# Two attention layers, an attention and state-space block, and an MLP

A Trainium2 kernel in raw Bass, and a series of changes to it. Each change is traced through the code, then its result is given.

The sync engine streams weight chunks into the four-slot ring `raw`; ACT rounds each chunk into `w_hi`, DVE forms the remainder `w_lo`, and PE multiplies both parts into one of two halves of `pg`. Each `unit` ends with an ACT and a DVE evacuation, or a nop in place of one, counted on `out_a` and `out_v`, which start with a credit of two, so that PE reuses a half only after its earlier evacuation. Attention heads and scan groups are hosted between the chunks of these units, using the four banks of `pa` and steps on Pool, ACT and DVE. `Marks` computes the count that each wait needs, including counts carried around the loops. Further order comes from named marks through `wait` and `last`, and from `fence`, which makes engines wait for full counts.

## The inputs

The reference program's inputs, by name, type and shape:

~~~text
x: float32 [1, 256, 2048]
norm_g: float32 [2, 2048]
w_in: float32 [2, 2048, 6208]
diff_lambda: float32 [2, 4, 64]
diff_subln_g: float32 [2, 128]
rel_bias_table: float32 [32, 8]
mla_q_norm_g: float32 [2, 512]
w_uq: float32 [2, 512, 1536]
mla_kv_norm_g: float32 [2, 512]
w_ukv: float32 [2, 512, 2048]
w_out: float32 [2, 2048, 2048]
final_norm_g: float32 [2048]
norm_mix_pre_2: float32 [1, 2048]
w_in_2: float32 [1, 2048, 12320]
conv_w_2: float32 [1, 4, 4096]
conv_b_2: float32 [1, 4096]
dt_bias_2: float32 [1, 32]
a_log_2: float32 [1, 32]
d_skip_2: float32 [1, 32]
ssm_norm_w_2: float32 [1, 2048]
w_out_2: float32 [1, 4096, 2048]
norm_mix_post_2: float32 [1, 2048]
norm_mlp_pre_2: float32 [1, 2048]
w_up_2: float32 [1, 2048, 8192]
w_down_2: float32 [1, 8192, 2048]
norm_mlp_post_2: float32 [1, 2048]
~~~

## The kernel

This version passes the check below. Parts that the changes do not touch are left out, as marked.

~~~python
import math
from contextlib import ExitStack, contextmanager
import concourse.bass as bass
from concourse import mybir
F32 = mybir.dt.float32
F32R = mybir.dt.float32r
ALU = mybir.AluOpType
ACT = mybir.ActivationFunctionType
ET = mybir.EngineType
AX = mybir.AxisListType
P = 128
D = 2048
S = 256
T = S // P
DEPTH = 2
UNIT = 512
KC = 2
CHUNK = KC * UNIT
RING = 4
KT = D // P
UC = KT // KC
EPS = 1e-6
NEG = -1e30
CREDIT = 512
DH, DQK, DV = 8, 64, 128
MH, NOPE, ROPE, MV = 8, 128, 64, 128
QR = KVR = 512
W_IN = 6208
SH, SG, HPG, SN = 32, 8, 4, 128
HD = 64
AH, AD = 16, 128
W_IN2 = 12320
XBC = 4096
FF = 8192
LAYER_CHUNKS = 12 * UC + 2 + 7 * 2 + 4 * UC
GT = UNIT // P
GROUPS = FF // UNIT
GROUP2_CHUNKS = 2 * (UC + D // UNIT * (GT // KC))
C_G, C_QG, C_KVG, C_SUB, C_LAM, C_INIT = 0, 16, 20, 24, 152, 408
C_N = 410
B_PRE, B_MLP, B_SSM, B_CW, B_CB, B_DTB, B_AL, B_DS = 0, 16, 32, 48, 176, 208, 240, 272
B_N = 304
class Mark:
    def __init__(self, sem, n, frames):
        self.sem, self.n, self.frames = sem, n, frames
class Marks:
    def __init__(self, nc, plan):
# ... lines 48 to 51 left out
        self.handle = {}
    def add(self, name, handle, start=0):
        self.handle[name], self.count[name] = handle, start
    def stride(self, frame, sem):
        return self.plan.get((frame, sem), 0)
    @contextmanager
    def loop(self, name, n, carry=()):
        for eng, names in carry:
            for m in names:
                if m in self.named:
                    self.wait(eng, self.named[m])
        start = dict(self.count)
        with self.nc.Fori(0, n, engines=(ET.PE, ET.Activation, ET.DVE, ET.Pool)) as i:
            frame = {"name": name, "var": i, "n": n, "live": True, "marks": {}}
            self.stack.append(frame)
            yield i
            self.stack.pop()
            frame["live"] = False
        for s in self.count:
            self.plan[(name, s)] = self.count[s] - start[s]
            self.count[s] = start[s] + n * (self.count[s] - start[s])
        for k, m in frame["marks"].items():
            self.plan[(name, "last", k)] = (m.sem, m.n)
    def done(self, ins, sem, name=None, by=1):
        ins.then_inc(self.handle[sem], by)
        self.count[sem] += by
        return self.keep(name, Mark(sem, self.count[sem], list(self.stack)))
    def keep(self, name, m):
        if name:
            self.named[name] = m
            for f in self.stack:
                f["marks"][name] = m
        return m
    def value(self, sem, n, frames, back=None):
        v = n
        for f in frames:
# ... lines 88 to 96 left out
        return v
    def wait_value(self, eng, sem, v, alone=True):
        self.eng[eng].wait_ge(self.handle[sem], v)
        if alone and not isinstance(v, int):
            self.eng[eng].sem_inc(self.handle["holder_" + eng])
    def wait(self, eng, m):
        if m is not None:
            self.wait_value(eng, m.sem, self.value(m.sem, m.n, m.frames))
    def wait_last(self, eng, name):
        if not self.stack:
# ... lines 107 to 113 left out
        sem, n = last
        self.wait_value(eng, sem, self.value(sem, n, list(self.stack), back=f))
def build(nc, plan, x, layer_c, w_in, w_uq, w_ukv, w_out, rel_table, block_c, rows_c, w_in_2,
          w_out_2, w_up, w_down, c_ident, c_tri, c_mask, c_bucket, c_rope, out):
    with ExitStack() as ctx:
        def sb(name, shape, dt=F32):
            return ctx.enter_context(nc.sbuf_tensor(name, shape, dt))
        def sem(name):
            return ctx.enter_context(nc.semaphore(name))
        M = Marks(nc, plan)
        pe, act, dve, pool, sp = nc.tensor, nc.scalar, nc.vector, nc.gpsimd, nc.sync
        wait, done, last, keep = M.wait, M.done, M.wait_last, M.keep
        raw = sb("raw", [P, RING, CHUNK])
        w_hi = sb("w_hi", [P, RING, CHUNK], F32R)
# ... lines 128 to 140 left out
        ARENA = 21 * 1024
        arena = sb("arena", [P, ARENA])
        stat = sb("stat", [P, 128])
        def cut(at, *shape):
            n = 1
            for v in shape:
                n *= v
            assert at + n <= ARENA, (at, n)
            ap = arena[:, at:at + n]
            if len(shape) == 2:
                return ap.rearrange("p (a b) -> p a b", b=shape[1])
            if len(shape) == 3:
                return ap.rearrange("p (a b c) -> p a b c", b=shape[1], c=shape[2])
            return ap
        pg = ctx.enter_context(nc.psum_tensor("pg", [P, 2, 2, 512], F32))
        pa = ctx.enter_context(nc.psum_tensor("pa", [P, 4, 512], F32))
        bias_dram = nc.dram_tensor("bias_scratch", (P, DH, 512), F32, kind="Internal").ap()
# ... lines 158 to 168 left out
        M.add("out_a", sem("out_a"), 2)
        M.add("out_v", sem("out_v"), 2)
        act.sem_inc(M.handle["out_a"], 2)
        dve.sem_inc(M.handle["out_v"], 2)
        for n in ("ld_x", "ld_table", "ld_const", "ld_layer", "ld_bias"):
            M.add(n, sem(n))
        vec_out = sem("vec_out")
        stored = sem("stored")
        def here(name):
            return M.value(name, M.count[name], M.stack)
        def stream():
            c = [0]
            def load(src, n, k, base):
                s = c[0] % RING
                num = base + c[0]
                M.wait_value("sp", "split", num + 1)
                dst = raw[:, s, 0:k * n].rearrange("p (k n) -> p k n", k=k)
                sp.dma_start(dst, src.rearrange("(k p) n -> p k n", p=P)).then_inc(landed[s], 32)
                c[0] += 1
            def units(w, col, n, base, chunks=UC):
                c0 = c[0]
                with sp.Fori(0, n) as u:
                    for j in range(chunks):
                        load(w[j * KC * P:(j + 1) * KC * P, bass.ds(u * UNIT + col, UNIT)], UNIT, KC,
                             base + u * chunks)
                assert chunks % RING == 0
                c[0] = c0 + n * chunks
            with sp.Fori(0, DEPTH) as l:
                lb = l * LAYER_CHUNKS
                win = w_in[bass.ds(l * D, D), :]
                units(win, 0, 8, lb)
                for j in range(2):
                    load(win[j * D // 2:(j + 1) * D // 2, W_IN - MH * MV - ROPE:W_IN - MH * MV],
                         ROPE, KT // 2, lb)
                units(win, 8 * UNIT, 2, lb)
                units(win, W_IN - MH * MV, 2, lb)
                uq = w_uq[bass.ds(l * QR, QR), :].rearrange("k (h c) -> k h c", h=MH)
                ukv = w_ukv[bass.ds(l * KVR, KVR), :].rearrange("k (h c) -> k h c", h=MH)
                def low_rank(w, c0, cn, h0, hn):
                    for j in range(2):
                        s = c[0] % RING
                        M.wait_value("sp", "split", lb + c[0] + 1)
                        for k in range(KC):
                            dst = raw[:, s, k * UNIT:(k + 1) * UNIT].rearrange("p (h c) -> p h c", h=hn)
# ... lines 213 to 236 left out
            def down(g, base):
                c0 = c[0]
                with sp.Fori(0, D // UNIT // 2) as u:
                    for j in range(RING):
                        e, k = j // (GT // KC), j % (GT // KC)
                        load(w_down[bass.ds(g + k * KC * P, KC * P),
                                    bass.ds(u * (2 * UNIT) + e * UNIT, UNIT)], UNIT, KC, base + u * RING)
                c[0] = c0 + D // UNIT * (GT // KC)
# ... lines 245 to 265 left out
        def split_next():
            s = M.count["rounded"] % RING
            M.count[f"landed{s}"] += 32
            M.wait_value("act", f"landed{s}", here(f"landed{s}"), alone=False)
            if chunk_no[0]:
                M.wait_value("act", "used", here("used"), alone=False)
            done(act.copy(w_hi[:, s, :], raw[:, s, :]), "rounded")
            M.wait_value("dve", "rounded", here("rounded"), alone=False)
            done(dve.tensor_tensor(w_lo[:, s, :], raw[:, s, :], w_hi[:, s, :].bitcast(F32),
                                   ALU.subtract), "split")
        hosted = {"at": 0, "steps": {}}
        def host(steps):
            hosted["at"], hosted["steps"] = 0, steps
            for f in steps.get(-1, ()):
                f()
        def multiply(emit):
            s = M.count["used"] % RING
            M.wait_value("pe", "split", here("used") + RING + 1, alone=False)
            done(emit(s), "used")
            chunk_no[0] += 1
# ... lines 286 to 288 left out
            hosted["at"] += 1
        def column_chunk(s, k0, par, first, final, a0):
            ins = None
            for kk in range(KC):
# ... lines 293 to 301 left out
            return ins
        def narrow_chunk(s, k0, par, first, final, n, kc):
            ins = None
            for kk in range(kc):
# ... lines 306 to 310 left out
            return ins
        def row_chunk(s, k0, par, first, final, a0, act_hi=None, act_lo=None, n=UNIT, kc=KC):
            ins = None
            for kk in range(kc):
# ... lines 315 to 322 left out
            return ins
        def unit(kind, evac, chunks=UC, a0=0, n=UNIT, kc=KC, hi=None, lo=None, after=None):
            par = M.count["unit"] % 2
            M.wait_value("pe", "out_a", here("unit") + 1)
            M.wait_value("pe", "out_v", here("unit") + 1)
            for j in range(chunks):
                if kind == "col":
                    def emit(s):
                        return column_chunk(s, j * kc, par, j == 0, j == chunks - 1, a0)
                elif kind == "narrow":
                    def emit(s):
                        return narrow_chunk(s, j * kc, par, j == 0, j == chunks - 1, n, kc)
                else:
                    def emit(s):
                        return row_chunk(s, j * kc, par, j == 0, j == chunks - 1, a0, hi, lo, n, kc)
                multiply(emit)
            M.count["unit"] += 1
            complete = Mark("used", M.count["used"], list(M.stack))
            wait("act", complete)
            wait("dve", complete)
            a, v = evac(par)
            done(v, "out_v")
            done(a or after(), "out_a")
        def copy_rows(dst):
            def evac(par):
                return (act.copy(dst(0), pg[:, par, 0, :]), dve.tensor_copy(dst(1), pg[:, par, 1, :]))
            return evac
        def copy_cols(dst):
            def evac(par):
                return (act.copy(dst(0), pg[:, par, 0, :].rearrange("p (f s) -> p f s", f=2)),
                        dve.tensor_copy(dst(1), pg[:, par, 1, :].rearrange("p (f s) -> p f s", f=2)))
            return evac
        def fence(engines=("pe", "act", "dve", "pool"), on=("pe", "act", "dve", "pool"), gemm=True):
            for e in engines:
                for o in on + (("used", "out_a", "out_v") if gemm else ()):
                    M.wait_value(e, o, here(o))
        def rstd(ss, dst, width):
            n = ss.shape[1]
            m = done(dve.tensor_scalar(ss, ss, 1.0 / width, EPS, ALU.mult, ALU.add), "dve")
            wait("pool", m)
            return done(pool.tensor_tensor(dst, ss, cvals[:, 1:2].to_broadcast([P, n]), ALU.pow), "pool")
        def transposer(src, a0, gain=None, diag=None, banks=(0, 1, 2, 3), free=None):
            def turn(kp):
                b = banks[kp % len(banks)]
                last("pe", f"bank{b}")
                for kk in range(2):
                    for t in range(T):
                        k = 2 * kp + kk
                        o = pa[:, b, kk * S + t * P:kk * S + (t + 1) * P]
                        if diag is None:
                            ins = pe.transpose(o, src(t)[:, k * P:(k + 1) * P], ident[:, :])
                        else:
                            ins = pe.matmul(o, src(t)[:, k * P:(k + 1) * P], diag(t), start=True,
                                            stop=True)
                m = done(ins, "pe")
                wait("act", m)
                wait("dve", m)
                if free:
                    free(kp)
                if gain is None:
                    dst_h = a_hi[:, a0 + 2 * kp:a0 + 2 * kp + 2, :]
                    dst_l = a_lo[:, a0 + 2 * kp:a0 + 2 * kp + 2, :]
                    ps = pa[:, b, :].rearrange("p (k s) -> p k s", k=2)
                    h = done(act.copy(dst_h, ps), "act")
                    wait("dve", h)
                    return done(dve.tensor_tensor(dst_l, ps, dst_h.bitcast(F32), ALU.subtract), "dve",
                                f"bank{b}")
                for kk in range(2):
                    k = 2 * kp + kk
                    h = done(act.activation(a_hi[:, a0 + k, :], pa[:, b, kk * S:(kk + 1) * S], ACT.Copy,
                                            scale=gain[:, k:k + 1]), "act")
                wait("dve", h)
                for kk in range(2):
                    k = 2 * kp + kk
                    m = done(dve.scalar_tensor_tensor(a_lo[:, a0 + k, :], pa[:, b, kk * S:(kk + 1) * S],
                                                      gain[:, k:k + 1], a_hi[:, a0 + k, :].bitcast(F32),
                                                      ALU.mult, ALU.subtract), "dve", f"bank{b}")
                return m
            return turn
        def feed(turn, n, ahead=3):
            marks = {}
            def bring(kp):
                marks[kp] = turn(kp)
            steps = {k: [] for k in range(-1, n)}
            for kp in range(n):
                steps[max(kp - ahead, -1)].append(lambda kp=kp: bring(kp))
            for kp in range(n):
                steps[kp - 1].append(lambda kp=kp: wait("pe", marks[kp]))
            return steps
        def square_sums(srcs, tmps, ss):
# ... lines 413 to 419 left out
        parts = stat[:, 0:2 * T * 2].rearrange("p (t i) -> p t i", t=T)
        def square_part(srcs, tmps, i):
            M.wait_value("act", "out_v", here("out_v"))
            for t in range(T):
                m = done(act.activation(tmps[t], srcs[t], ACT.Square, accum_out=parts[:, t, i:i + 1]), "act",
                         "parts")
            return m
        def sum_parts():
            last("dve", "parts")
            two = stat[:, 12:16].rearrange("p (t i) -> p t i", t=T)
            ss = stat[:, 8:10].rearrange("p (t i) -> p t i", t=T)
            wait("dve", done(dve.tensor_tensor(two, parts[:, :, 0:2], parts[:, :, 2:4], ALU.add), "dve"))
            wait("dve", done(dve.tensor_tensor(ss, two[:, :, 0:1], two[:, :, 1:2], ALU.add), "dve"))
            return stat[:, 8:10]
        def diag_of(ready, n=T):
# ... lines 435 to 438 left out
            return m
        def norm_diag(srcs, tmps, width):
            n = len(srcs)
            for m in square_sums(srcs, tmps, stat[:, 32:32 + n]):
                wait("dve", m)
            wait("pe", diag_of(rstd(stat[:, 32:32 + n], stat[:, 40:40 + n], width), n))
        def scaled_halves(ops, tmps):
            done(dve.memset(parts, 0.0), "dve", "parts")
            for t in range(T):
                for i in range(1 + t):
                    n = D // (1 + t)
                    cols = slice(i * n, (i + 1) * n)
                    m = done(ops(t, cols), "dve")
                    last("act", "parts")
                    wait("act", m)
                    done(act.activation(tmps[t][:, cols], xres[:, t, cols], ACT.Square,
                                        accum_out=parts[:, t, i:i + 1]), "act", "parts")
            wait("pe", diag_of(rstd(sum_parts(), stat[:, 40:42], D)))
        ROWS = ((0, P, P), (P, 3 * P, 0))
        def head(e, stage, score, maps, mask, scale, weights, pt, v, finish, turned=None, dest=None):
            base = 64 + 32 * e
            n = 2 * maps
            ot = pa[:, 1, 0:S] if maps == 1 else pa[:, 3, S:2 * S]
            mx, neg, den, rec = (stat[:, base + n * i:base + n * (i + 1)] for i in range(4))
            box = {}
            def stage_step():
                last("pool", "scored")
                last("pool", "maxed")
                box["staged"] = stage()
            def score_step():
                wait("pe", box["staged"])
                last("pe", "maxed")
                m = done(score(), "pe", "scored")
# ... lines 472 to 490 left out
            def turn_step():
                wait("pe", box["weighed"])
                last("pe", "pt_copied")
                for b in range(3):
# ... lines 495 to 500 left out
            def apply_step():
                wait("pe", box["pt"])
                last("pe", "finished")
                if maps == 2:
# ... lines 505 to 507 left out
                pe.matmul(o[:, 1, :], pt[:, P:2 * P], v(0), start=True, stop=False)
                m = done(pe.matmul(o[:, 1, :], pt[:, 2 * P:3 * P], v(1), start=False, stop=True), "pe",
                         "applied")
                if turned is not None:
                    last("dve", "out_turned")
                box["finished"] = keep("finished", finish(e, o, rec, m, box["rec"]))
            def move_step():
                wait("pe", box["finished"])
                last("pe", "moved")
                for t in range(T):
                    ins = pe.transpose(ot[:, t * P:(t + 1) * P], turned[:, t, :], ident[:, :])
                m = done(ins, "pe", "out_turned")
                wait("act", m)
                m = done(act.copy(dest[0], ot), "act")
                wait("dve", m)
                done(dve.tensor_tensor(dest[1], ot, dest[0].bitcast(F32), ALU.subtract),
                     "dve", "moved")
            return stage_step, score_step, turn_step, apply_step, move_step
        def schedule(heads, at):
            steps = {-1: [heads[0][0]]}
            for i, (h, when) in enumerate(zip(heads, at)):
                for rank, slot in enumerate(when, 1):
                    fs = steps.setdefault(slot, [])
                    fs.append(h[rank])
                    if rank == 1 and i + 1 < len(heads):
                        fs.append(heads[i + 1][0])
            return steps
        def flat(ap):
            return ap.rearrange("p a s -> p (a s)")
# ... lines 537 to 545 left out
        for dst, src in ((bucket[0:33, :], c_bucket), (table[0:32, :], rel_table)):
            act.dma_start(dst, src).then_inc(M.handle["ld_table"], 16)
        M.count["ld_table"] = 2 * 16
        sp.dma_start(ident[:, :], c_ident).then_inc(M.handle["ld_x"], 16)
        for t in range(T):
            sp.dma_start(xres[:, t, :], x[t * P:(t + 1) * P, :]).then_inc(M.handle["ld_x"], 16)
        M.count["ld_x"] = 3 * 16
        for dst, src in ((tri[:, :], c_tri), (masks[:, :, :], c_mask), (bc[:, :], block_c),
                         (rope[:, :, :, :], c_rope)):
            act.dma_start(dst, src).then_inc(M.handle["ld_const"], 16)
        M.count["ld_const"] = 4 * 16
        done(dve.memset(cvals[:, 1:2], -0.5), "dve")
        m_tab = done(dve.memset(table[32:33, :], 1.0), "dve")
        done(dve.memset(ones[:, :], 1.0), "dve")
        M.wait_value("pe", "ld_table", M.count["ld_table"])
        wait("pe", m_tab)
        vmarks = {}
        for h in range(DH):
            if h >= 4:
                wait("pe", vmarks[h - 4])
            m = done(pe.matmul(pa[:, h % 4, :], table[0:33, h:h + 1].to_broadcast([33, P]),
# ... lines 567 to 592 left out
        def load_layer(l):
            M.wait_value("pool", "dve", here("dve"))
            pool.dma_start(lc[:, :], layer_c[bass.ds(l * P, P), :]).then_inc(M.handle["ld_layer"], 16)
            M.count["ld_layer"] += 16
        load_layer(0)
# ... lines 598 to 601 left out
        pool.wait_ge(vec_out, 16)
        pool.dma_start(bias[:, :, :], skew).then_inc(M.handle["ld_bias"], 16)
        M.count["ld_bias"] = 16
        for _ in range(RING):
            split_next()
        with M.loop("layer", DEPTH) as l:
            for e in ("act", "dve"):
                M.wait_value(e, "ld_layer", here("ld_layer"))
            for i in range(2):
                m = done(dve.tensor_tensor_reduce(lamt[:, i, :], lc[:, C_LAM + 128 * i:C_LAM + 128 * i + 64],
# ... lines 612 to 625 left out
            for e in ("act", "dve", "pool"):
                M.wait_value(e, "ld_bias", M.count["ld_bias"])
                M.wait_value(e, "ld_const", M.count["ld_const"])
            with M.loop("v_za", 2) as u:
                for e in range(2):
                    unit("row", copy_rows(lambda t: tok[:, t, bass.ds(u * (2 * UNIT) + e * UNIT, UNIT)]))
            unit("narrow", lambda par: (act.nop(), dve.tensor_copy(kr_f[0:ROPE, :], pg[0:ROPE, par, 0, 0:S])),
                 chunks=2, n=ROPE, kc=KT // 2)
            kr_there = Mark("out_v", M.count["out_v"], list(M.stack))
            fence(("act", "pool"), on=())
            for t in range(T):
                m = done(act.activation(tok[:, t, 1024:2048], tok[:, t, 1024:2048], ACT.Silu), "act")
            fence(("dve",))
            for t in range(T):
                za = tok[:, t, 1024:2048].rearrange("p (h v) -> p h v", h=DH)
# ... lines 641 to 644 left out
            def diff_head(h, e):
                def stage():
                    done(pool.tensor_copy(q_s, flat(qkT[:, bass.ds(h, 1), :])), "pool")
                    done(pool.tensor_copy(k_s, flat(qkT[:, bass.ds(h + DH, 1), :])), "pool")
                    return done(pool.tensor_copy(b_st, flat(bias[:, bass.ds(h, 1), :])), "pool")
                def score():
                    for mm in range(2):
                        r = slice(mm * DQK, (mm + 1) * DQK)
                        pe.matmul(pa[:, mm, 0:P], q_s[r, 0:P], k_s[r, 0:P], start=True, stop=True)
                        ins = pe.matmul(pa[:, mm, P:3 * P], q_s[r, P:S], k_s[r, 0:S], start=True,
                                        stop=True)
                    return ins
                def weights(_, m, rec, rm):
                    wait("dve", rm)
                    m = done(dve.tensor_scalar(rec[:, 2:4], rec[:, 2:4], stat[:, 62:63], None, ALU.mult),
                             "dve")
                    for t, (a, b, _) in enumerate(ROWS):
                        m2 = done(dve.tensor_scalar(sc[0][:, 0, a:b], sc[0][:, 0, a:b], rec[:, t:t + 1],
                                                    None, ALU.mult), "dve")
                    wait("dve", m2)
                    last("dve", "turned0")
                    for t, (a, b, _) in enumerate(ROWS):
                        m = done(dve.scalar_tensor_tensor(w_s[:, a:b], sc[0][:, 1, a:b],
                                                          rec[:, 2 + t:3 + t], sc[0][:, 0, a:b],
                                                          ALU.mult, ALU.add), "dve")
                    return w_s, m
                def finish(_, o, rec, m, rm):
                    ss, rs = stat[:, 80:82], stat[:, 82:84]
                    wait("act", m)
                    for t in range(T):
                        last("act", "junk")
                        m = done(act.activation(junk, o[:, t, :], ACT.Square, accum_out=ss[:, t:t + 1]),
                                 "act", "junk")
                    wait("dve", m)
                    m = rstd(ss, rs, DV)
                    wait("dve", m)
                    for t in range(T):
                        m = done(dve.scalar_tensor_tensor(og[:, t, :], o[:, t, :], rs[:, t:t + 1],
                                                          tok[:, t, bass.ds(h * DV + 1024, DV)],
                                                          ALU.mult, ALU.mult), "dve")
                    return m
                return head(0, stage, score, 2, b_st, DQK ** -0.5, weights, pt_s,
                            lambda t: tok[:, t, bass.ds(h * DV, DV)], finish, og,
                            (flat(b_hi[:, bass.ds(h, 1), :]), flat(b_lo[:, bass.ds(h, 1), :])))
            for b in range(4):
                last("pe", f"bank{b}")
            for e in ("out_a", "out_v"):
                M.wait_value("pe", e, here(e))
            with M.loop("c_zb", 2) as u:
                host(schedule([diff_head(u * 4 + e, e) for e in range(4)],
                              [(0, 3, 4, 6), (4, 7, 8, 10), (7, 10, 11, 13), (11, 14, 15, 15)]))
                for e in range(2):
                    unit("row", copy_rows(lambda t: tok[:, t, bass.ds(u * (2 * UNIT) + (2048 + e * UNIT),
                                                                      UNIT)]))
            host({})
            fence()
            norm_diag([tok[:, t, 2048 + UNIT * i:2048 + UNIT * (i + 1)] for i in range(2) for t in range(T)],
                      [tmp[:, t, UNIT * i:UNIT * (i + 1)] for i in range(2) for t in range(T)], QR)
            turn_c = [transposer(lambda t, i=i: tok[:, t, 2048 + UNIT * i:2048 + UNIT * (i + 1)], 4 * i,
                                 lc[:, gc:gc + 4], lambda t, i=i: diags[:, 2 * i + t, :],
                                 banks=(2 * i, 2 * i + 1)) for i, gc in ((0, C_QG), (1, C_KVG))]
            def turn_kr():
                wait("pe", kr_there)
                for t in range(T):
                    ins = pe.transpose(pa[:, 3, t * ROPE:(t + 1) * ROPE], kr_f[0:ROPE, t * P:(t + 1) * P],
                                       ident[0:ROPE, 0:ROPE])
                wait("act", done(ins, "pe"))
                done(act.copy(kr, pa[:, 3, 0:T * ROPE].rearrange("p (t c) -> p t c", t=T)), "act", "bank3")
            steps = feed(turn_c[0], 2)
            steps[0].insert(0, turn_kr)
            latent_kv = []
            steps[0].append(lambda: latent_kv.append(turn_c[1](0)))
            steps[1].append(lambda: latent_kv.append(turn_c[1](1)))
            host(steps)
            unit("row", copy_rows(lambda t: tok[:, t, 2048:2048 + UNIT]), chunks=2, a0=0)
            host({})
            fence(("dve",), on=())
            for t in range(T):
# ... lines 723 to 744 left out
            def turn_roped():
# ... lines 746 to 759 left out
                done(act.copy(krT, pa[:, 2, 0:S]), "act")
            host({3: [lambda: [wait("pe", m) for m in latent_kv]], 7: [turn_roped]})
            for i in range(4):
                unit("col", copy_cols(lambda half: qkT[:, 4 * i + 2 * half:4 * i + 2 * half + 2, :]),
# ... lines 764 to 773 left out
                def stage():
                    if e % 2 == 0:
                        done(pool.tensor_copy(b_st, flat(qrT[:, bass.ds(hp * 2 + e // 2, 1), :])), "pool")
                    return done(pool.tensor_copy(q_s, flat(qkT[:, bass.ds(hp * 4 + e, 1), :])), "pool")
# ... lines 778 to 796 left out
            def add_x(u, e):
                def evac(par):
                    xs = [xres[:, t, bass.ds(u * (2 * UNIT) + e * UNIT, UNIT)] for t in range(T)]
                    done(dve.tensor_tensor(xs[0], xs[0], pg[:, par, 0, :], ALU.add), "dve")
                    return act.nop(), dve.tensor_tensor(xs[1], xs[1], pg[:, par, 1, :], ALU.add)
# ... lines 802 to 810 left out
            fence(("pool",), gemm=False)
            pool.dma_start(gain_f, rows_c[0:P, :]).then_inc(M.handle["ld_layer"], 16)
            M.count["ld_layer"] += 16
            for u in range(2):
# ... lines 815 to 822 left out
            square_part([xres[:, t, 3 * UNIT:] for t in range(T)], [tmp[:, t, 3 * UNIT:] for t in range(T)], 3)
            wait("pe", diag_of(rstd(sum_parts(), stat[:, 40:42], D)))
        rows = cut(18 * 1024, D)
        def load_row(i):
            M.wait_value("pool", "dve", here("dve"))
            pool.dma_start(rows, rows_c[i * P:(i + 1) * P, :]).then_inc(M.handle["ld_layer"], 16)
            M.count["ld_layer"] += 16
        tmp2 = cut(8 * 1024, T, D)
        xt, st = [xres[:, t, :] for t in range(T)], [tmp2[:, t, :] for t in range(T)]
        M.wait_value("dve", "ld_layer", here("ld_layer"))
        z = cut(0, T, D)
        qkT2 = cut(4 * 1024, 32, S)
        v2t = cut(12 * 1024, T, D)
        done(dve.tensor_copy(stat[:, 42:44], stat[:, 40:42]), "dve")
        wait("dve", Mark("dve", M.count["dve"], []))
        scaled_halves(lambda t, c: dve.scalar_tensor_tensor(xres[:, t, c], xres[:, t, c],
                                                            stat[:, 42 + t:43 + t], gain_f[:, c],
# ... lines 840 to 853 left out
            def stage():
                return done(pool.tensor_copy(q_s, flat(qkT2[:, bass.ds(hp * 8 + e, 1), :])), "pool")
# ... lines 856 to 870 left out
        with M.loop("z", 2) as u:
            host(schedule([dilated_head(u, e) for e in range(8)],
                          [(k, min(k + 2, 15), min(k + 3, 15)) for k in (0, 2, 4, 6, 8, 10, 11, 13)]))
            for e in range(2):
                unit("row", copy_rows(lambda t: z[:, t, bass.ds(u * (2 * UNIT) + e * UNIT, UNIT)]))
        host({})
        fence(("act", "dve", "pool"))
        for t in range(T):
            done(act.activation(z[:, t, :], z[:, t, :], ACT.Silu), "act")
        dt = cut(16 * 1024, T, SH)
        dt_f = cut(16896, S)
        unit("narrow", lambda par: (act.nop(), dve.tensor_copy(dt_f[0:SH, :], pg[0:SH, par, 0, 0:S])),
             chunks=1, n=SH, kc=KT)
        fence(("pe",), on=())
        for t in range(T):
            ins = pe.transpose(pa[:, 3, t * SH:(t + 1) * SH], dt_f[0:SH, t * P:(t + 1) * P],
                               ident[0:SH, 0:SH])
        m = done(ins, "pe")
        wait("dve", m)
        m = done(dve.tensor_copy(dt, pa[:, 3, 0:T * SH].rearrange("p (t c) -> p t c", t=T)), "dve", "bank3")
        wait("dve", m)
        A = 16 * 1024 + 64
# ... lines 893 to 898 left out
        def chain(ins):
            m = done(ins, "dve")
            wait("dve", m)
            return m
# ... lines 903 to 924 left out
        def dt_sums():
# ... lines 926 to 930 left out
                     "pe")
            wait("dve", m)
            done(dve.tensor_copy(acs[:, 0, :], pa[:, 3, 0:SH]), "dve")
            chain(dve.tensor_copy(acs[:, 2, :], pa[:, 3, SH:2 * SH]))
            done(dve.tensor_tensor(acs[:, 1, :], acs[:, 0, :], pa[:, 3, 2 * SH:3 * SH], ALU.subtract),
                 "dve", "bank3")
        xbc = cut(4 * 1024, 32, S)
        def conv(u, e):
            def evac(par):
                def tap(f, j):
                    return bc[:, bass.ds(u * 32 + (B_CW + (4 * e + f) * 4 + j), 1)]
                def dst(f, a=0, b=S):
                    return flat(xbc[:, bass.ds(u * 8 + (4 * e + f), 1), a:b])
                ps = [pg[:, par, f // 2, (f % 2) * S:(f % 2 + 1) * S] for f in range(4)]
                for f in range(4):
                    cb = bc[:, bass.ds(u * 8 + (B_CB + 4 * e + f), 1)]
                    m = done(dve.tensor_scalar(dst(f), ps[f], tap(f, 3), cb, ALU.mult, ALU.add), "dve")
                for j in (1, 2, 3):
                    wait("dve", m)
                    for f in range(4):
                        v = dve.scalar_tensor_tensor(dst(f, j), ps[f][:, 0:S - j], tap(f, 3 - j),
                                                     dst(f, j), ALU.mult, ALU.add)
                        if not (j == 3 and f == 3):
                            m = done(v, "dve")
                return None, v
            return evac
        def silu_tiles(u, e):
            wait("act", Mark("out_v", M.count["out_v"], list(M.stack)))
            t4 = xbc[:, bass.ds(u * 8 + 4 * e, 4), :]
            return act.activation(t4, t4, ACT.Silu)
# ... lines 961 to 981 left out
        last_unit = 3 * UC
        def tile_free(kp):
            M.wait_value("act", "used", M.count["used"])
        turn_y = transposer(lambda t: v2t[:, t, :], 0, banks=(2, 3), free=tile_free)
# ... lines 986 to 997 left out
        G = 12 * 1024
# ... lines 999 to 1001 left out
        ac_s = cut(G + 656, 3, HPG)
        dec = cut(G + 1024, HPG, 3 * P)
        xdt = cut(G + 2560, T, HPG, HD)
        yb = cut(G + 3072, T, HPG * HD)
        ysq = cut(G + 3584, HPG * HD)
        mix = cut(4 * 1024, T, D)
        def scan_group(g, e):
            x_g = xs[:, :, bass.ds(g * (HPG * HD), HPG * HD)].rearrange("p t (r c) -> p t r c", r=HPG)
            box = {}
            def stage():
                last("pool", "scored")
                last("pool", "decayed")
                done(pool.tensor_copy(b_s, flat(xbc[:, bass.ds(g + 16, 1), :])), "pool")
                done(pool.tensor_copy(da_s, dA[:, :, bass.ds(g * HPG, HPG)]), "pool")
                box["staged"] = done(pool.tensor_copy(ac_s, acs[:, :, bass.ds(g * HPG, HPG)]), "pool")
            def score():
                wait("pe", box["staged"])
                last("pe", "decayed")
                c_g = flat(xbc[:, bass.ds(g + 24, 1), :])
# ... lines 1021 to 1056 left out
            def apply():
                wait("pe", box["m"])
                wait("pe", box["x"])
                last("pe", "summed")
                for r in range(HPG):
# ... lines 1062 to 1075 left out
                    m = done(act.activation(ysq, yb[:, t, :], ACT.Square, accum_out=stat[:, 28 + t:29 + t]),
                             "act", "junk")
                wait("dve", m)
                m = rstd(stat[:, 28:30], stat[:, 30:32], HPG * HD)
                wait("dve", m)
                for t in range(T):
                    m = done(dve.tensor_scalar(zg[:, t, :], yb[:, t, :], stat[:, 30 + t:31 + t], None,
                                               ALU.mult), "dve", "gated")
                keep(f"gated{e}", m)
            return stage, score, apply
        def put(dst, u, e, add):
            def evac(par):
                d = [dst[:, t, bass.ds(u * (2 * UNIT) + e * UNIT, UNIT)] for t in range(T)]
                if not add:
                    return act.copy(d[0], pg[:, par, 0, :]), dve.tensor_copy(d[1], pg[:, par, 1, :])
                done(dve.tensor_tensor(d[0], d[0], pg[:, par, 0, :], ALU.add), "dve")
                return act.nop(), dve.tensor_tensor(d[1], d[1], pg[:, par, 1, :], ALU.add)
            return evac
        with M.loop("out_att", 2) as u:
            g4 = [scan_group(u * 4 + e, e) for e in range(4)]
            host({-1: [g4[0][0]], 0: [g4[0][1], g4[1][0]], 4: [g4[0][2], g4[1][1], g4[2][0]],
                  8: [g4[1][2], g4[2][1], g4[3][0]], 11: [g4[2][2]], 12: [g4[3][1]], 15: [g4[3][2]]})
            for e in range(2):
                unit("row", put(mix, u, e, False))
        host({})
        fence(("pool",))
        load_row(1)
        turn_z = transposer(lambda t: z[:, t, :], 0, bc[:, B_SSM:B_SSM + KT], banks=(0, 1, 2))
        last("pe", "decayed")
        def turn_group(kp):
            last("pe", f"gated{max(kp - 4, 0)}")
            return turn_z(kp)
        host(feed(turn_group, UC))
        tmp3 = cut(12 * 1024, T, D)
        def gained(i):
            c = slice(i * UNIT, (i + 1) * UNIT)
            square_part([mix[:, t, c] for t in range(T)], [tmp3[:, t, c] for t in range(T)], i)
            wait("dve", Mark("out_v", M.count["out_v"], []))
            for t in range(T):
                done(dve.tensor_tensor(tmp2[:, t, c], mix[:, t, c], rows[:, c], ALU.mult), "dve")
        M.wait_value("dve", "ld_layer", here("ld_layer"))
        for i in range(D // UNIT):
            unit("row", put(mix, i // 2, i % 2, True))
            gained(i)
        host({})
        m = rstd(sum_parts(), stat[:, 42:44], D)
        wait("dve", m)
        scaled_halves(lambda t, c: dve.scalar_tensor_tensor(xres[:, t, c], tmp2[:, t, c],
                                                            stat[:, 42 + t:43 + t], xres[:, t, c],
                                                            ALU.mult, ALU.add), st)
        done(dve.memset(mix, 0.0), "dve")
        load_row(2)
        host(feed(transposer(lambda t: xres[:, t, :], 0, bc[:, B_MLP:B_MLP + KT],
                             lambda t: diags[:, t, :]), UC))
        h_t = cut(0, 2, 2, UNIT)
        def up(b):
            def evac(par):
                for i in range(2):
                    r = h_t[:, b, i, :]
# ... lines 1135 to 1149 left out
        def down(b, name):
            last("pe", f"hidden{b}")
            with M.loop(name, 2) as u:
                for e in range(2):
                    unit("row", put(mix, u, e, True), chunks=GT // KC, hi=b_hi[:, 4 * b:4 * b + 4, :],
                         lo=b_lo[:, 4 * b:4 * b + 4, :])
# ... lines 1156 to 1158 left out
        with M.loop("groups", GROUPS // 2 - 1):
            for b in range(2):
                up(1 - b)
                down(b, f"down{b}")
        fence(("pe",), gemm=False)
        up(1)
        down(0, "down_last0")
        down(1, "down_last1")
        fence()
        M.wait_value("dve", "ld_layer", here("ld_layer"))
        for t in range(T):
            done(dve.tensor_tensor(tmp2[:, t, :], mix[:, t, :], rows, ALU.mult), "dve")
            m = done(act.activation(tmp3[:, t, :], mix[:, t, :], ACT.Square, accum_out=stat[:, t:t + 1]),
                     "act")
        wait("dve", m)
        wait("dve", rstd(stat[:, 0:2], stat[:, 2:4], D))
        for t in range(T):
            m = done(dve.scalar_tensor_tensor(xres[:, t, :], tmp2[:, t, :], stat[:, 2 + t:3 + t],
                                              xres[:, t, :], ALU.mult, ALU.add), "dve")
            wait("act", m)
            act.dma_start(out[t * P:(t + 1) * P, :], xres[:, t, :]).then_inc(stored, 16)
        act.wait_ge(stored, T * 16)
    return M.plan
def _rope_consts(np):
    pos = np.arange(S, dtype=np.float32)
# ... lines 1184 to 1208 left out
def kernel(**inputs):
# ... lines 1210 to 1212 left out
    g = {k: np.ascontiguousarray(v) for k, v in inputs.items()}
    def cols(v):
        return v.reshape(-1, P).T
    def rows(v):
        return np.broadcast_to(v.reshape(1, -1), (P, v.size))
    layer_c = []
# ... lines 1219 to 1243 left out
    for real in (False, True):
        plan["real"] = real
        nc = bacc.Bacc("TRN2", target_bir_lowering=False, num_devices=1)
        args = {k: nc.dram_tensor(f"in_{k}", v.shape, mybir.dt.from_np(v.dtype),
                                  kind="ExternalInput").ap() for k, v in arrays.items()}
        out = nc.dram_tensor("out_x", (S, D), F32, kind="ExternalOutput").ap()
# ... lines 1250 to 1253 left out
~~~

## The check

Each version is built for the chip and then run in the instruction-level simulator with its race detector on. The run must end, and the outputs must be finite and agree with the reference within bounds. A version can fail by a data race (a PSUM bank conflict among them), a semaphore race, a deadlock, NaN or inf, wrong values, a read of memory that it has not written, or a refusal by the build. The simulator fills memory that was never written with NaN and refuses most reads of bytes that still belong to an earlier tile.

## Change 1, to the kernel above

~~~diff
--- before.py
+++ after.py
@@ -629,9 +629,9 @@
             with M.loop("v_za", 2) as u:
                 for e in range(2):
                     unit("row", copy_rows(lambda t: tok[:, t, bass.ds(u * (2 * UNIT) + e * UNIT, UNIT)]))
-            unit("narrow", lambda par: (act.nop(), dve.tensor_copy(kr_f[0:ROPE, :], pg[0:ROPE, par, 0, 0:S])),
+            unit("narrow", lambda par: (act.copy(kr_f[0:ROPE, :], pg[0:ROPE, par, 0, 0:S]), dve.nop()),
                  chunks=2, n=ROPE, kc=KT // 2)
-            kr_there = Mark("out_v", M.count["out_v"], list(M.stack))
+            kr_there = Mark("out_a", M.count["out_a"], list(M.stack))
             fence(("act", "pool"), on=())
             for t in range(T):
                 m = done(act.activation(tok[:, t, 1024:2048], tok[:, t, 1024:2048], ACT.Silu), "act")
@@ -688,8 +688,6 @@
                             (flat(b_hi[:, bass.ds(h, 1), :]), flat(b_lo[:, bass.ds(h, 1), :])))
             for b in range(4):
                 last("pe", f"bank{b}")
-            for e in ("out_a", "out_v"):
-                M.wait_value("pe", e, here(e))
             with M.loop("c_zb", 2) as u:
                 host(schedule([diff_head(u * 4 + e, e) for e in range(4)],
                               [(0, 3, 4, 6), (4, 7, 8, 10), (7, 10, 11, 13), (11, 14, 15, 15)]))
@@ -879,7 +877,7 @@
             done(act.activation(z[:, t, :], z[:, t, :], ACT.Silu), "act")
         dt = cut(16 * 1024, T, SH)
         dt_f = cut(16896, S)
-        unit("narrow", lambda par: (act.nop(), dve.tensor_copy(dt_f[0:SH, :], pg[0:SH, par, 0, 0:S])),
+        unit("narrow", lambda par: (act.copy(dt_f[0:SH, :], pg[0:SH, par, 0, 0:S]), dve.nop()),
              chunks=1, n=SH, kc=KT)
         fence(("pe",), on=())
         for t in range(T):
~~~

The change moves the evacuations into `kr_f` and `dt_f` from DVE to ACT, points `kr_there` at `out_a`, and drops the PE's `out_a` and `out_v` waits before `c_zb`. Two things are to be checked: whether the PE's reads of `tok` in `c_zb` remain ordered after all its writers, and whether `out_v`, now incremented by `dve.nop()`, still guards every DVE evacuation it counts.

`tok` is written by the `v_za` evacuations on ACT and DVE. `fence(("act", "pool"), on=())` holds Pool until `out_a` and `out_v` are complete; `stage` then runs on Pool, `score_step` waits for `box["staged"]`, and `apply_step` comes after it. PE's reads of `tok` remain ordered. `kr_there` now names `out_a`, counted by the real `act.copy`, and ACT's queue is strict FIFO, so that count is sound.

`out_v` starts at 2, and the eight units before the narrow one bring it to 10. The narrow unit's `dve.nop()` brings it to 11. By the Trainium skill's PSUM page a nop runs on the sequencer and waits only for dispatch of what precedes it. PE entered the narrow unit on a wait for 9, so `wait("dve", complete)` does not prove unit 7's copy finished.

With the direct waits gone, the first `c_zb` unit, number 9, waits for 10. Unit 7's copy or the nop can supply that step. On the nop, PE starts writing half 1 of `pg` while DVE still reads it for unit 7. The `dt_f` nop is followed by `fence(("pe",), on=())`, which demands the full count, so the fault lies before `c_zb`.

Verdict: it fails with a semaphore race.

Result: the version failed with a semaphore race.

~~~text
SemaphoreRace: DVE (I-3747) increments semaphore 117:out_v from 10 to 11 and is not ordered after PE (I-3890)'s wait for it >= 10, which can be met by DVE (I-3645) (incremented it to 10) and also by this update: on hardware the wait may pass after either.
~~~

## Change 2, to the kernel above

~~~diff
--- before.py
+++ after.py
@@ -454,6 +454,16 @@
                     done(act.activation(tmps[t][:, cols], xres[:, t, cols], ACT.Square,
                                         accum_out=parts[:, t, i:i + 1]), "act", "parts")
             wait("pe", diag_of(rstd(sum_parts(), stat[:, 40:42], D)))
+        def move(turned, dest, ot):
+            last("pe", "finished")
+            last("pe", "moved")
+            for t in range(T):
+                ins = pe.transpose(ot[:, t * P:(t + 1) * P], turned[:, t, :], ident[:, :])
+            m = done(ins, "pe", "out_turned")
+            wait("act", m)
+            m = done(act.copy(dest[0], ot), "act")
+            wait("dve", m)
+            return done(dve.tensor_tensor(dest[1], ot, dest[0].bitcast(F32), ALU.subtract), "dve", "moved")
         ROWS = ((0, P, P), (P, 3 * P, 0))
         def head(e, stage, score, maps, mask, scale, weights, pt, v, finish, turned=None, dest=None):
             base = 64 + 32 * e
@@ -512,19 +522,12 @@
                     last("dve", "out_turned")
                 box["finished"] = keep("finished", finish(e, o, rec, m, box["rec"]))
             def move_step():
-                wait("pe", box["finished"])
-                last("pe", "moved")
-                for t in range(T):
-                    ins = pe.transpose(ot[:, t * P:(t + 1) * P], turned[:, t, :], ident[:, :])
-                m = done(ins, "pe", "out_turned")
-                wait("act", m)
-                m = done(act.copy(dest[0], ot), "act")
-                wait("dve", m)
-                done(dve.tensor_tensor(dest[1], ot, dest[0].bitcast(F32), ALU.subtract),
-                     "dve", "moved")
+                move(turned, dest, ot)
             return stage_step, score_step, turn_step, apply_step, move_step
-        def schedule(heads, at):
+        def schedule(heads, at, carried=None):
             steps = {-1: [heads[0][0]]}
+            if carried:
+                steps[carried[0]] = [carried[1]]
             for i, (h, when) in enumerate(zip(heads, at)):
                 for rank, slot in enumerate(when, 1):
                     fs = steps.setdefault(slot, [])
@@ -557,6 +560,7 @@
         done(dve.memset(cvals[:, 1:2], -0.5), "dve")
         m_tab = done(dve.memset(table[32:33, :], 1.0), "dve")
         done(dve.memset(ones[:, :], 1.0), "dve")
+        done(dve.memset(cut(18944, S), 0.0), "dve")
         M.wait_value("pe", "ld_table", M.count["ld_table"])
         wait("pe", m_tab)
         vmarks = {}
~~~

The change moves the body of `move_step` into a function `move` that waits by `last("pe", "finished")`, gives `schedule` an optional `carried` step, and zeroes `cut(18944, S)` at the start. Two things are to be checked: whether the latest `finished` mark at each call of `move` belongs to the head being moved, and whether the memset is ordered against every other access to those arena bytes.

`apply_step` runs `box["finished"] = keep("finished", finish(...))`, and `keep` stores that same mark under the name which `last("pe", "finished")` looks up. In `c_zb` the apply slots are 4, 8, 11 and 15, and the move slots 6, 10, 13 and 15. In slot 15 `schedule` appends rank 3 before rank 4. Each `move` therefore finds its own head's mark. The old `move_step` read `box["finished"]`, so in any schedule the apply is built first; a later mark from the same `finish` would be a higher count on one semaphore and cover the earlier. No call passes `carried`, so `schedule` builds the same steps.

The memset covers arena words 18944 to 19199 and counts on `dve`. `load_layer(0)` has Pool wait for `here("dve")`, which includes it, before its DMA. ACT and DVE wait for `ld_layer` at the top of the layer, so their work there follows the memset. The printed buffer over these words is `rows`, words 18432 to 20479; `load_row` waits on `dve` before filling it. No printed startup line names these words. The kernel above passes without the memset, so nothing in it needs the zeroes.

Verdict: it passes the check.

Result: the version passed the check.

## Change 3, to the kernel above

~~~diff
--- before.py
+++ after.py
@@ -629,9 +629,9 @@
             with M.loop("v_za", 2) as u:
                 for e in range(2):
                     unit("row", copy_rows(lambda t: tok[:, t, bass.ds(u * (2 * UNIT) + e * UNIT, UNIT)]))
-            unit("narrow", lambda par: (act.nop(), dve.tensor_copy(kr_f[0:ROPE, :], pg[0:ROPE, par, 0, 0:S])),
+            unit("narrow", lambda par: (act.copy(kr_f[0:ROPE, :], pg[0:ROPE, par, 0, 0:S]), dve.nop()),
                  chunks=2, n=ROPE, kc=KT // 2)
-            kr_there = Mark("out_v", M.count["out_v"], list(M.stack))
+            kr_there = Mark("out_a", M.count["out_a"], list(M.stack))
             fence(("act", "pool"), on=())
             for t in range(T):
                 m = done(act.activation(tok[:, t, 1024:2048], tok[:, t, 1024:2048], ACT.Silu), "act")
@@ -879,7 +879,7 @@
             done(act.activation(z[:, t, :], z[:, t, :], ACT.Silu), "act")
         dt = cut(16 * 1024, T, SH)
         dt_f = cut(16896, S)
-        unit("narrow", lambda par: (act.nop(), dve.tensor_copy(dt_f[0:SH, :], pg[0:SH, par, 0, 0:S])),
+        unit("narrow", lambda par: (act.copy(dt_f[0:SH, :], pg[0:SH, par, 0, 0:S]), dve.nop()),
              chunks=1, n=SH, kc=KT)
         fence(("pe",), on=())
         for t in range(T):
~~~

The change moves the evacuations of the two narrow units, into `kr_f` and `dt_f`, from DVE to ACT, leaves a `dve.nop()` for `out_v`, and points `kr_there` at `out_a`. Two things are to be checked: whether ACT's writes to `kr_f` and `dt_f` are ordered after all earlier uses of their bytes, and whether the increment of `out_v` by `dve.nop()` keeps every wait on `out_v` sound.

`kr_f` is read by PE's transposes in `turn_kr`, and ACT itself waits for them there through `wait("act", done(ins, "pe"))`, so its copy in the next layer comes after. The line that places `kr_f` is left out, but at the next layer's top ACT also waits for `ld_layer`, which includes the `gain_f` load issued behind `fence(("pool",), gemm=False)` and its four full counts. `kr_there` takes the `out_a` count of that copy, an engine instruction in a strict FIFO queue, so the transposes follow the write. `dt_f` is arena words 16896 to 17151; ACT passed `fence(("act", "dve", "pool"))`, seven full counts, just before writing it. `fence(("pe",), on=())` then holds the transposes until `out_a` is complete.

By the Trainium skill's PSUM page a nop may count before earlier engine work ends. `out_v` goes from 2 through the eight earlier units to 10, and the nop makes 11. ACT, Pool and then PE wait for 11, which needs all nine increments, so the nop cannot stand in for a copy. The first `c_zb` unit's wait for 10 comes after PE has seen 11.

At `dt_f`, DVE's own fence waited for every earlier `out_v` step, so no copy is outstanding when the second nop counts, and PE again waits for the full value. Every printed wait on `out_v` keeps its meaning.

Verdict: it passes the check.

Result: the version passed the check.
